# Per-layer value count, fused residual-update and split loop, and layout of the dt transposes

A Trainium2 kernel in raw Bass, reviewed for correctness before it was run.

## The reference

~~~python
import math
import jax, jax.numpy as jnp
from jax import lax
import numpy as np
D_MODEL = 1024
BATCH = 1
SEQ = 256
DEPTH = 2
DEC_BATCH = 8
DEC_SEQ = 8
PAST_LEN = 2048
PAGE_SIZE = 128
N_META = 16
SSD_EXPAND = 2
D_INNER = SSD_EXPAND * D_MODEL
HEAD_DIM = 64
N_HEADS = D_INNER // HEAD_DIM
N_GROUPS = 4
D_STATE = 128
CONV_K = 4
CONV_DIM = D_INNER + 2 * N_GROUPS * D_STATE
CHUNK = 128
POOL_WINDOWS = (2, 4, 8, 16)
N_POOL_GROUPS = 4
POOL_DIM = D_MODEL
POOL_GROUP_DIM = POOL_DIM // N_POOL_GROUPS
MAX_WIN = 16
D_FF = ((8 * D_MODEL // 3 + 127) // 128) * 128
IN_COLS = D_INNER + CONV_DIM + N_HEADS + POOL_DIM + 2 * D_MODEL
EPS = 1e-6
kernel_name = 'hybrid_ssd_pool_macaron_decode_step'
def rmsnorm(x, g):
    xf = x.astype(jnp.float32)
    out = xf * lax.rsqrt(jnp.mean(xf * xf, axis=-1, keepdims=True) + EPS) * g.astype(jnp.float32)
    return out.astype(x.dtype)
def swiglu(h, w_in, w_out):
    gate, up = jnp.split(h @ w_in, 2, axis=-1)
    return (jax.nn.silu(gate) * up) @ w_out
def depthwise_causal_conv(full, w, b):
    c = full.shape[-1]
    out = lax.conv_general_dilated(full, w[:, None, :].astype(full.dtype), window_strides=(1,), padding='VALID',
                                   dimension_numbers=('NWC', 'WIO', 'NWC'), feature_group_count=c)
    return out + b.astype(full.dtype)
def ssd_scan(xh, dt, a_neg, bm, cm, init, front, chunk):
    b, t, h, p = xh.shape
    g, n = bm.shape[2], bm.shape[3]
    r = h // g
    back = (-(front + t)) % chunk
    def pad(v):
        return jnp.pad(v, [(0, 0), (front, back)] + [(0, 0)] * (v.ndim - 2))
    xh, dt, bm, cm = pad(xh), pad(dt), pad(bm), pad(cm)
    nc = (front + t + back) // chunk
    xc = xh.reshape(b, nc, chunk, g, r, p)
    dtc = dt.reshape(b, nc, chunk, g, r)
    bc = bm.reshape(b, nc, chunk, g, n)
    cc = cm.reshape(b, nc, chunk, g, n)
    acum = jnp.cumsum(dtc * a_neg.reshape(g, r), axis=2)
    xdt = xc * dtc[..., None]
    causal = jnp.tril(jnp.ones((chunk, chunk), dtype=bool))[:, :, None, None]
    seg = acum[:, :, :, None] - acum[:, :, None, :]
    lmat = jnp.exp(jnp.where(causal, seg, -jnp.inf))
    cb = jnp.einsum('bcign,bcjgn->bcijg', cc, bc)
    y_intra = jnp.einsum('bcijgr,bcjgrp->bcigrp', cb[..., None] * lmat, xdt)
    decay_end = jnp.exp(acum[:, :, -1:] - acum)
    cs = jnp.einsum('bcjgn,bcjgrp->bcgrpn', bc, xdt * decay_end[..., None])
    chunk_decay = jnp.exp(acum[:, :, -1])
    def step(s, inp):
        cs_c, d_c = inp
        return s * d_c[..., None, None] + cs_c, s
    final, prev = lax.scan(step, init.reshape(b, g, r, p, n),
                           (jnp.moveaxis(cs, 1, 0), jnp.moveaxis(chunk_decay, 1, 0)))
    prev = jnp.moveaxis(prev, 0, 1)
    y_inter = jnp.einsum('bcign,bcgrpn->bcigrp', cc, prev) * jnp.exp(acum)[..., None]
    y = (y_intra + y_inter).reshape(b, nc * chunk, h, p)[:, front:front + t]
    return y, final.reshape(b, h, p, n)
def multiscale_pool(u, buf, pos0, w_grp, scale):
    b, t, _ = u.shape
    pw = MAX_WIN - 1
    full = jnp.concatenate([buf.astype(u.dtype), u], axis=1)
    csum = jnp.cumsum(jnp.pad(full.astype(jnp.float32), ((0, 0), (1, 0), (0, 0))), axis=1)
    pos = pos0 + jnp.arange(t)
    means = []
    for k, w in enumerate(POOL_WINDOWS):
        lo, hi = k * POOL_GROUP_DIM, (k + 1) * POOL_GROUP_DIM
        s = csum[:, pw + 1:pw + 1 + t, lo:hi] - csum[:, pw + 1 - w:pw + 1 - w + t, lo:hi]
        cnt = jnp.minimum(pos + 1, w).astype(jnp.float32)
        means.append(s / cnt[None, :, None])
    pooled = jnp.stack(means, axis=2) - u.astype(jnp.float32).reshape(b, t, N_POOL_GROUPS, POOL_GROUP_DIM)
    mixed = jnp.einsum('btgc,gcd->btgd', pooled.astype(u.dtype), w_grp).reshape(b, t, POOL_DIM) * scale
    return mixed, full[:, -pw:]
def mixer(h, ssm0, conv0, pool0, pos0, front, chunk, prm, l):
    b, t, _ = h.shape
    f32 = jnp.float32
    proj = h @ prm['w_in'][l]
    o1 = D_INNER
    o2 = o1 + CONV_DIM
    o3 = o2 + N_HEADS
    o4 = o3 + POOL_DIM
    o5 = o4 + D_MODEL
    z, xbc, dt_raw = proj[..., :o1], proj[..., o1:o2], proj[..., o2:o3]
    u, g_ssd, g_pool = proj[..., o3:o4], proj[..., o4:o5], proj[..., o5:]
    full = jnp.concatenate([conv0.astype(xbc.dtype), xbc], axis=1)
    xbc = jax.nn.silu(depthwise_causal_conv(full, prm['conv_w'][l], prm['conv_b'][l]))
    new_conv = full[:, -(CONV_K - 1):]
    gn = N_GROUPS * D_STATE
    xs = xbc[..., :D_INNER].reshape(b, t, N_HEADS, HEAD_DIM).astype(f32)
    bm = xbc[..., D_INNER:D_INNER + gn].reshape(b, t, N_GROUPS, D_STATE).astype(f32)
    cm = xbc[..., D_INNER + gn:].reshape(b, t, N_GROUPS, D_STATE).astype(f32)
    dt = jax.nn.softplus(dt_raw.astype(f32) + prm['dt_bias'][l].astype(f32))
    a_neg = -jnp.exp(prm['a_log'][l].astype(f32))
    y, new_ssm = ssd_scan(xs, dt, a_neg, bm, cm, ssm0.astype(f32), front, chunk)
    y = y + prm['d_skip'][l].astype(f32)[:, None] * xs
    y = y.reshape(b, t, D_INNER).astype(h.dtype)
    y = rmsnorm(y * jax.nn.silu(z), prm['ssd_norm'][l])
    ssd_out = y @ prm['w_ssd_branch'][l]
    pooled, new_pool = multiscale_pool(u, pool0, pos0, prm['pool_w'][l], prm['pool_scale'][l])
    pool_out = pooled @ prm['w_pool_branch'][l]
    merged = jax.nn.sigmoid(g_ssd) * ssd_out + jax.nn.sigmoid(g_pool) * pool_out
    return merged @ prm['w_out'][l], new_ssm.astype(h.dtype), new_conv, new_pool
def run_trunk(x, ssm, conv, pool, pos0, front, chunk, prm):
    new_ssm, new_conv, new_pool = [], [], []
    for l in range(DEPTH):
        f = swiglu(rmsnorm(x, prm['ln_ffn1_pre'][l]), prm['ffn1_w_in'][l], prm['ffn1_w_out'][l])
        x = x + 0.5 * rmsnorm(f, prm['ln_ffn1_post'][l])
        m, s, c, p = mixer(rmsnorm(x, prm['ln_mix_pre'][l]), ssm[l], conv[l], pool[l], pos0, front, chunk, prm, l)
        x = x + rmsnorm(m, prm['ln_mix_post'][l])
        f = swiglu(rmsnorm(x, prm['ln_ffn2_pre'][l]), prm['ffn2_w_in'][l], prm['ffn2_w_out'][l])
        x = x + 0.5 * rmsnorm(f, prm['ln_ffn2_post'][l])
        new_ssm.append(s)
        new_conv.append(c)
        new_pool.append(p)
    return x, jnp.stack(new_ssm), jnp.stack(new_conv), jnp.stack(new_pool)
def setup_inputs(seed: int = 0) -> dict:
    key = jax.random.key(seed)
    ks = iter(jax.random.split(key, 40))
    f32 = jnp.float32
    def nrm(shape, scale):
        return jax.random.normal(next(ks), shape, f32) * scale
    def gain(width):
        return 1.0 + nrm((DEPTH, width), 0.05)
    x_prompt = nrm((BATCH, SEQ, D_MODEL), 1.0)
    x_sample = nrm((DEC_BATCH, DEC_SEQ, D_MODEL), 1.0)
    state_ssm = nrm((DEPTH, DEC_BATCH, N_HEADS, HEAD_DIM, D_STATE), 0.1)
    state_conv = nrm((DEPTH, DEC_BATCH, CONV_K - 1, CONV_DIM), 1.0)
    state_pool = nrm((DEPTH, DEC_BATCH, MAX_WIN - 1, POOL_DIM), 1.0)
    meta_tokens = nrm((N_META, D_MODEL), 1.0)
    ln_ffn1_pre = gain(D_MODEL)
    ln_ffn1_post = gain(D_MODEL)
    ffn1_w_in = nrm((DEPTH, D_MODEL, 2 * D_FF), D_MODEL ** -0.5)
    ffn1_w_out = nrm((DEPTH, D_FF, D_MODEL), D_FF ** -0.5)
    ln_mix_pre = gain(D_MODEL)
    ln_mix_post = gain(D_MODEL)
    w_in = nrm((DEPTH, D_MODEL, IN_COLS), D_MODEL ** -0.5)
    conv_w = nrm((DEPTH, CONV_K, CONV_DIM), CONV_K ** -0.5)
    conv_b = nrm((DEPTH, CONV_DIM), 0.02)
    dt0 = jnp.exp(jax.random.uniform(next(ks), (DEPTH, N_HEADS), f32, math.log(1e-3), math.log(1e-1)))
    dt_bias = dt0 + jnp.log(-jnp.expm1(-dt0))
    a_log = jnp.log(jax.random.uniform(next(ks), (DEPTH, N_HEADS), f32, 1.0, 16.0))
    d_skip = 1.0 + nrm((DEPTH, N_HEADS), 0.1)
    ssd_norm = gain(D_INNER)
    w_ssd_branch = nrm((DEPTH, D_INNER, D_MODEL), D_INNER ** -0.5)
    pool_w = nrm((DEPTH, N_POOL_GROUPS, POOL_GROUP_DIM, POOL_GROUP_DIM), POOL_GROUP_DIM ** -0.5)
    pool_scale = gain(POOL_DIM)
    w_pool_branch = nrm((DEPTH, POOL_DIM, D_MODEL), POOL_DIM ** -0.5)
    w_out = nrm((DEPTH, D_MODEL, D_MODEL), D_MODEL ** -0.5)
    ln_ffn2_pre = gain(D_MODEL)
    ln_ffn2_post = gain(D_MODEL)
    ffn2_w_in = nrm((DEPTH, D_MODEL, 2 * D_FF), D_MODEL ** -0.5)
    ffn2_w_out = nrm((DEPTH, D_FF, D_MODEL), D_FF ** -0.5)
    return {'x_prompt': x_prompt, 'x_sample': x_sample, 'state_ssm': state_ssm, 'state_conv': state_conv,
            'state_pool': state_pool, 'meta_tokens': meta_tokens, 'ln_ffn1_pre': ln_ffn1_pre,
            'ln_ffn1_post': ln_ffn1_post, 'ffn1_w_in': ffn1_w_in, 'ffn1_w_out': ffn1_w_out,
            'ln_mix_pre': ln_mix_pre, 'ln_mix_post': ln_mix_post, 'w_in': w_in, 'conv_w': conv_w,
            'conv_b': conv_b, 'dt_bias': dt_bias, 'a_log': a_log, 'd_skip': d_skip, 'ssd_norm': ssd_norm,
            'w_ssd_branch': w_ssd_branch, 'pool_w': pool_w, 'pool_scale': pool_scale,
            'w_pool_branch': w_pool_branch, 'w_out': w_out, 'ln_ffn2_pre': ln_ffn2_pre,
            'ln_ffn2_post': ln_ffn2_post, 'ffn2_w_in': ffn2_w_in, 'ffn2_w_out': ffn2_w_out}
def reference(x_prompt, x_sample, state_ssm, state_conv, state_pool, meta_tokens, ln_ffn1_pre, ln_ffn1_post,
              ffn1_w_in, ffn1_w_out, ln_mix_pre, ln_mix_post, w_in, conv_w, conv_b, dt_bias, a_log, d_skip,
              ssd_norm, w_ssd_branch, pool_w, pool_scale, w_pool_branch, w_out, ln_ffn2_pre, ln_ffn2_post,
              ffn2_w_in, ffn2_w_out):
    prm = dict(ln_ffn1_pre=ln_ffn1_pre, ln_ffn1_post=ln_ffn1_post, ffn1_w_in=ffn1_w_in, ffn1_w_out=ffn1_w_out,
               ln_mix_pre=ln_mix_pre, ln_mix_post=ln_mix_post, w_in=w_in, conv_w=conv_w, conv_b=conv_b,
               dt_bias=dt_bias, a_log=a_log, d_skip=d_skip, ssd_norm=ssd_norm, w_ssd_branch=w_ssd_branch,
               pool_w=pool_w, pool_scale=pool_scale, w_pool_branch=w_pool_branch, w_out=w_out,
               ln_ffn2_pre=ln_ffn2_pre, ln_ffn2_post=ln_ffn2_post, ffn2_w_in=ffn2_w_in, ffn2_w_out=ffn2_w_out)
    bp = x_prompt.shape[0]
    dtype = x_prompt.dtype
    meta = jnp.broadcast_to(meta_tokens.astype(dtype)[None], (bp, N_META, D_MODEL))
    xp = jnp.concatenate([meta, x_prompt], axis=1)
    ssm_z = jnp.zeros((DEPTH, bp, N_HEADS, HEAD_DIM, D_STATE), dtype)
    conv_z = jnp.zeros((DEPTH, bp, CONV_K - 1, CONV_DIM), dtype)
    pool_z = jnp.zeros((DEPTH, bp, MAX_WIN - 1, POOL_DIM), dtype)
    front = (-N_META) % CHUNK
    yp, ssm_p, conv_p, pool_p = run_trunk(xp, ssm_z, conv_z, pool_z, 0, front, CHUNK, prm)
    y_prompt = yp[:, N_META:]
    sample_chunk = min(CHUNK, x_sample.shape[1])
    y_sample, ssm_s, conv_s, pool_s = run_trunk(x_sample, state_ssm, state_conv, state_pool, PAST_LEN, 0,
                                                sample_chunk, prm)
    return (y_prompt, y_sample, ssm_p, conv_p, pool_p, ssm_s, conv_s, pool_s)
_drawn_inputs = setup_inputs
def setup_inputs(seed=0):
    import zlib
    import numpy as np
    out = dict(_drawn_inputs(seed))
    spreads = {}
    factors = {}
    for name, (base, spread) in spreads.items():
        noise = np.random.default_rng([zlib.crc32(name.encode()), seed]).standard_normal(out[name].shape)
        drawn = base * np.exp(spread * noise) if base else spread * noise
        out[name] = __import__('jax').numpy.asarray(drawn.astype(out[name].dtype))
    for name, factor in factors.items():
        out[name] = (out[name] * factor).astype(out[name].dtype)
    return out
~~~

## The kernel before

This version failed with a data race:

~~~text
RaceCondition: Single-core race (core 0)
READ(alo) without proper synchronization with prior op WRITE(alo) which is DVE instruction #146, but this READ is only synchronized with DVE instructions through #145.
Prior Instruction I-2915 : DVE TensorScalarPtr wait:S[hi_part_ready]>=R[DVE_tmp_2903] out=[dt.float32r@alo_set+2352:[[2688, 128], [1, 336]]] in=[dt.float32@x_set+2352:[[2688, 128], [1, 336]], dt.float32@par_set:R[DVE_tmp_2911][[544, 128], [1, 1]], dt.float32@ahi_set+2352:[[2688, 128], [1, 336]]] op0=AluOpType.mult reverse0=False op1=AluOpType.subtract reverse1=False apply_transpose=False is_tensor_scalar_addr=False is_scalar_tensor_tensor=True is_tensor_tensor_scan=False negate_second_output=False  update:S[a_tile_ready]++1
Current Instruction I-5855 :  PE Matmult out=[dt.float32@gb0_set:[[512, 128], [1, 336]]] in=[dt.float32r@alo_set+2352:[[2688, 128], [1, 336]], dt.float32r@whi_set+896:[[4096, 128], [1, 128]]] start_tensor_calc=False stop_tensor_calc=False tile_size=(128, 128) tile_position=(0, 0) 
~~~

Parts that the change does not touch are left out, as marked.

~~~python
from contextlib import ExitStack
import concourse.bass as bass
from concourse import mybir
from concourse.alu_op_type import AluOpType as ALU
ACT = mybir.ActivationFunctionType
F32 = mybir.dt.float32
F32R = mybir.dt.float32r
P = 128
D_MODEL, D_FF, D_INNER, DEPTH = 1024, 2816, 2048, 2
N_HEADS, HEAD_DIM, N_GROUPS, D_STATE = 32, 64, 4, 128
SEQS, STEPS, N_META, SEQ = 8, 8, 16, 256
CONV_K, MAX_WIN = 4, 16
EPS = 1e-6
KD, KF, KI = D_MODEL // P, D_FF // P, D_INNER // P
SAMPLE = SEQS * STEPS
T = SAMPLE + N_META + SEQ
CHUNKS = [(0, SAMPLE + N_META), (SAMPLE + N_META, P), (SAMPLE + N_META + P, P)]
NXBC = KI + 2 * N_GROUPS
HIST = CONV_K - 1
CSTRIDE = STEPS + HIST
CW = SEQS * CSTRIDE + HIST + N_META + SEQ
CP = SEQS * CSTRIDE
PHIST = MAX_WIN - 1
PSTRIDE = STEPS + PHIST
PW = SEQS * PSTRIDE + PHIST + N_META + SEQ
PP = SEQS * PSTRIDE
CKEEP = HIST * (SEQS + 1)
PKEEP = PHIST * (SEQS + 1)
UT = 8
RING = 4
OUT_UNITS = 3
AHEAD = 2
G_F1A, G_F1B, G_MA, G_MB, G_F2A, G_F2B = (KD * i for i in range(6))
G_SSD = 6 * KD
G_D = G_SSD + KI
G_PS = G_D + KI
G_CB = G_PS + KD
G_CW = G_CB + NXBC
G_DTB = G_CW + CONV_K * NXBC
G_AL = G_DTB + N_HEADS
NPAR = G_AL + N_HEADS
C_ID = 0
C_TRI1 = C_ID + P
C_TRI0 = C_TRI1 + P
C_LAT1 = C_TRI0 + P
C_LAT0 = C_LAT1 + P
C_ONE = C_LAT0 + P
C_META = C_ONE + P
C_SEL = C_META + P
C_BLK = C_SEL + N_HEADS
C_CNT = C_BLK + SEQS
NCON = C_CNT + 4 * PHIST
N_G = 2 * (2 * KF + KD) + 1 + 2 * N_GROUPS + 2 * KI + 3 * KD + KD + 2 * KD + KD
N_A = 3 * KD
N_B = 2 * KF + KI + 3 * KD
N_HI = N_A + N_B
N_VAL = 2 * KF + KI + 2 * KD + 4 * KD
N_GATE = 2 * KF + KI + 2 * KD
N_SQ = 3 * KD + 3 * KD + KI
N_SUM = 3 * KD
N_XSUM = 3 * (KD - 1)
N_STAT = 7
N_PBT = 2
ST_F1A, ST_F1B, ST_MA, ST_Y, ST_MB, ST_F2A, ST_F2B = range(N_STAT)
V_F1, V_X1, V_Y = KD, KD + KF, 2 * KD + KF
V_U = V_Y + KI
V_MG, V_X2, V_F2 = V_U + KD, V_U + 2 * KD, V_U + 3 * KD
H_F1, H_X1, H_Y = KD, KD + KF, 2 * KD + KF
H_U = H_Y + KI
H_PW, H_MG, H_X2, H_F2 = (H_U + KD * i for i in range(1, 5))
S_F1, S_X1, S_Y = KD, 2 * KD, 3 * KD
S_WO, S_X2, S_F2 = (S_Y + KI + KD * i for i in range(3))
MASKED = -30000.0
PW_UNITS = (2, 1, 1)
PHASES = {
    "f1i": (2 * KF, 2 * KF), "f1o": (OUT_UNITS * KD, KD), "dt": (1, 1), "bc": (2 * N_GROUPS, 2 * N_GROUPS),
    "ssd": (2 * KI, 2 * KI), "mix": (4 * KD, 3 * KD), "pw": (len(PW_UNITS), KD),
    "pbr": (2 * KD, 2 * KD), "wo": (KD, KD), "f2i": (2 * KF, 2 * KF), "f2o": (OUT_UNITS * KD, KD),
}
U0, M0 = {}, {}
UNITS = N_M = 0
for _name, (_u, _m) in PHASES.items():
    U0[_name], M0[_name] = UNITS, N_M
    UNITS, N_M = UNITS + _u, N_M + _m
assert N_M == N_G and UNITS % RING == 0
def z_at(t, last):
    return 2 * t + (1 if last else 2)
def slot_of(phase, n):
    return (U0[phase] + n) % RING
XS_BANK, Z_BANK = 1, 0
U_BANK, GATE_BANK, SB_BANK = 1, 2, 3
SO = SEQS * P + P
DK = 3 * N_HEADS
# ... lines 94 to 100 left out
def build(nc, x_in, wts, par_in, con_in, own_dram, cst_in, pst_in, ssm_in, y_out, ssm_out, conv_out, pool_out):
    with ExitStack() as ctx:
        def sb(name, shape, dt=F32):
            return ctx.enter_context(nc.sbuf_tensor(name, shape, dt))
        def sem(name):
            return ctx.enter_context(nc.semaphore(name))
        align = 32
        b_at = -(-nc.sbuf_base // align) * align
        bhi = sb("bhi", [P, KF, T], F32R)
        blo = sb("blo", [P, KF, T], F32R)
        tail_at = [b_at + KI * T * 4, b_at + (KF + KI) * T * 4]
        tail = [nc.alloc_sbuf_tensor_at(f"tail{i}", [P, (KF - KI) * T], F32, offset=o) for i, o in enumerate(tail_at)]
        x = sb("x", [P, KD, T])
# ... lines 114 to 185 left out
        gb = [ctx.enter_context(nc.psum_tensor(f"gb{i}", [P, 512], F32)) for i in range(RING)]
        kb = [ctx.enter_context(nc.psum_tensor(f"kb{i}", [P, 512], F32)) for i in range(4)]
# ... lines 188 to 243 left out
        s_out = sem("y_stored")
        def cc(c, n=P, rows=P):
            return con[0:rows, c:c + n]
        def tri(c):
# ... lines 248 to 250 left out
        def _(sp_):
            sp_.dma_start(x[:, :, :], x_in).then_inc(s_in, 16)
            sp_.dma_start(par[:, :, :], par_in).then_inc(s_in, 16)
            sp_.dma_start(con[:, :], con_in).then_inc(s_in, 16)
            sp_.dma_start(own_in, own_dram).then_inc(s_in, 16)
# ... lines 256 to 268 left out
        def _(pool):
# ... lines 270 to 284 left out
            def sum_x(L, u, n, s0):
                ahead(L, u)
                for k in range(1, KD):
                    pool.wait_ge(sq_done, L * N_SQ + s0 + k + 1)
                    if k == 1:
                        pool.tensor_tensor(acc[:, :], sq[:, 0, :], sq[:, 1, :], ALU.add).then_inc(x_sum, 1)
                        ahead(L, u + 1)
                    else:
                        pool.wait_ge(x_sum, L * N_XSUM + n * (KD - 1) + k - 1)
                        pool.tensor_tensor(acc[:, :], acc[:, :], sq[:, k % RING, :], ALU.add).then_inc(x_sum, 1)
            def ssd_step(L, t, q, last):
                u = U0["ssd"] + 2 * t
# ... lines 297 to 321 left out
        def _(act):
# ... lines 323 to 336 left out
            def root(L, n):
                act.wait_ge(stat_full, L * N_STAT + n + 1)
                e = 1 if n in (ST_F1B, ST_F2B) else 0
                scale = (4.0 if e else 1.0) / (D_INNER if n == ST_Y else D_MODEL)
                act.activation(kb[0][:, 0:T], kb[0][:, 0:T], ACT.Sqrt, bias=eps[:, e:e + 1], scale=scale).then_inc(sd_done, 1)
            def split_x(L, gain, n, v0, phase):
                ahead(L, phase, 0)
                for k in range(KD):
                    act.wait_ge(val_in, L * N_VAL + v0 + k + 1)
                    act.activation(ahi[:, k, :], x[:, k, :], ACT.Copy, scale=par[:, L, gain + k:gain + k + 1]).then_inc(hi_done, 1)
                    if k >= RING:
                        act.wait_ge(x_sum, L * N_XSUM + n * (KD - 1) + max(1, k - RING))
# ... lines 349 to 351 left out
            def ffn_in(L, ph_, v0):
                m0 = M0[ph_]
                def group(i, first):
                    for q in range(2):
                        if not (first and q == 0):
                            ahead(L, ph_, 2 * q, RING * i)
                        act.wait_ge(g_out, L * N_G + m0 + RING * i + 2 * q + 1 + RING)
                        act.activation(t_b[:, 2 * q, :], t_a[:, 2 * q, :], ACT.Silu).then_inc(gate_done, 1)
                        if not (first and q == 0):
                            ahead(L, ph_, 2 * q + 1, RING * i)
                        act.wait_ge(val_in, L * N_VAL + v0 + 2 * i + q + 1)
                        act.activation(bhi[:, 2 * i + q, :], t_b[:, 2 * q + 1, :], ACT.Copy).then_inc(hi_done, 1)
                group(0, True)
# ... lines 365 to 392 left out
            def ssd_step(L, t, q, last):
# ... lines 394 to 402 left out
                if not last:
                    exp_l(L, t + 1)
                act.wait_ge(val_in, L * N_VAL + V_Y + t + 1)
                if not last:
                    exp_e()
                    act.wait_ge(st_dec, L * KI + t + 1)
                    load_states(L, t + 1)
                act.activation(bhi[:, t, :], t_a[:, 3, :], ACT.Copy, scale=par[:, L, bass.ds(G_SSD + t, 1)]).then_inc(hi_done, 1)
                act.activation(sq[:, 0, :], t_a[:, 3, :], ACT.Square).then_inc(sq_done, 1)
                act.wait_ge(so_done, L * KI + t + 1)
                act.dma_start(ssm_out[L * KI + t, :, :], so).then_inc(so_free, 16)
            def load_states(L, t):
                act.dma_start(st[:, :], ssm_in[L * KI + t, :, :]).then_inc(st_landed, 16)
            def evict_bt(L, g):
                act.wait_ge(bt_full, L * N_GROUPS + g + 1)
                act.activation(bt[:, g, :, :].rearrange("p c n -> p (c n)"), kb[g % 2][:, 0:3 * P], ACT.Copy).then_inc(bt_free, 1)
            for s in range(AHEAD):
                act.wait_ge(w_landed[s], 16)
                split(s, s)
            act.wait_ge(s_eps, 1)
            with act.Fori(0, DEPTH) as L:
# ... lines 424 to 431 left out
                for c in range(2 * N_GROUPS):
                    ahead(L, "dt", c + 2)
                    if c == 1:
                        act.activation(ea[:, :], par[:, L, G_AL:G_AL + N_HEADS], ACT.Exp)
                        act.wait_ge(dt_a, L * 2 + 1)
                        act.activation(sp[:, 2, :], sp[:, 1, :], ACT.Exp, scale=-1.0).then_inc(dt_b, 1)
                    if c == 2:
                        act.wait_ge(dt_a, L * 2 + 2)
                        act.activation(sp[:, 4, :], sp[:, 3, :], ACT.Ln).then_inc(dt_b, 1)
                    if c == 2 * N_GROUPS - 1:
                        act.wait_ge(cum_full, L + 1)
                        act.activation(dec[:, :], kb[3][:, 0:2 * DK + SEQS * N_HEADS], ACT.Exp).then_inc(dec_done, 1)
                    silu_xbc(L, c, bc[:, c, :])
                    store_conv_rows(L, c)
# ... lines 446 to 460 left out
                def gate(m, first):
# ... lines 462 to 466 left out
                    act.wait_ge(g_out, L * N_G + M0["mix"] + 3 * m + 2 + RING)
                    act.activation(t_b[:, 0, :], t_a[:, 0, :], ACT.Sigmoid).then_inc(gate_done, 1)
                    ahead(L, "mix", 3, 4 * m)
                gate(0, True)
# ... lines 471 to 475 left out
                for k in range(KD):
                    act.wait_ge(val_in, L * N_VAL + V_U + k + 1)
                    act.activation(bhi[:, k, :], pooled[:, k, :], ACT.Copy).then_inc(hi_done, 1)
                g = 0
                for n, groups in enumerate(PW_UNITS):
                    ahead(L, "pw", n)
                    for m in range(2 * g, 2 * (g + groups)):
                        act.wait_ge(g_full, L * N_G + M0["pw"] + m + 1)
                        act.activation(bhi[:, KD + m, :], gb[m % RING][:, 0:T], ACT.Copy,
                                       scale=par[:, L, G_PS + m:G_PS + m + 1]).then_inc(hi_done, 1)
                    g += groups
                with act.Fori(0, KD // 2) as i:
                    for j in range(2):
                        ahead(L, "pbr", 2 * j, RING * i)
                        act.wait_ge(g_out, L * N_G + M0["pbr"] + RING * i + 2 * j + 1 + RING)
                        act.activation(t_b[:, 2 * j, :], t_a[:, 2 * j, :], ACT.Sigmoid).then_inc(gate_done, 1)
                        ahead(L, "pbr", 2 * j + 1, RING * i)
                        act.wait_ge(val_in, L * N_VAL + V_MG + 2 * i + j + 1)
                        act.activation(bhi[:, 2 * i + j, :], t_b[:, 2 * j + 1, :], ACT.Copy).then_inc(hi_done, 1)
                out_squares(L, "wo", 1)
# ... lines 496 to 500 left out
                root(L, ST_F2B)
            act.wait_ge(val_in, DEPTH * N_VAL + KD)
            act.dma_start(y_out, x[:, :, :]).then_inc(s_out, 16)
            act.wait_ge(s_out, 16)
# ... lines 505 to 508 left out
        def _(dve):
            dve.sem_inc(g_out, RING)
            dve.sem_inc(s_hfree, 1)
            dve.sem_inc(cso_free, 16)
            dve.sem_inc(so_free, 16)
            dve.memset(eps[:, 0:1], EPS)
            dve.memset(eps[:, 1:2], 4 * EPS).then_inc(s_eps, 1)
            dve.memset(ztile[:, :], 0.0)
            dve.memset(xp[:, :], 0.0)
            dve.memset(ss[:, :].bitcast(F32), 1.0)
            dve.memset(lst[:, :].bitcast(F32), 1.0).then_inc(consts, 1)
            dve.wait_ge(s_in, 64)
            dve.sem_inc(val_in, KD)
            def pcol(L, c):
                return par[:, L, bass.ds(c, 1)]
            def inverse(L, n, dst):
                dve.wait_ge(sd_done, L * N_STAT + n + 1)
                dve.reciprocal(dst[:, :], kb[0][:, 0:T])
                dve.drain()
            def clear_acc():
                dve.memset(acc[:, :], 0.0)
                dve.drain()
            def split_tile(L, k, gain, h0):
                dve.wait_ge(hi_done, L * N_HI + h0 + k + 1)
                dve.scalar_tensor_tensor(alo[:, k, :], x[:, k, :], pcol(L, gain + k), ahi[:, k, :].bitcast(F32),
                                         ALU.mult, ALU.subtract).then_inc(a_done, 1)
            def update_x(L, gain, nxt=None):
                lag = 2
                for s in range(KD + (lag + 1 if nxt else 1)):
                    if s < KD:
                        dve.scalar_tensor_tensor(t_a[:, s % RING, :], fo[:, s, :], pcol(L, gain + s), rpost[:, :], ALU.mult, ALU.mult)
                    if 1 <= s <= KD:
                        dve.tensor_tensor(x[:, s - 1, :], x[:, s - 1, :], t_a[:, (s - 1) % RING, :], ALU.add).then_inc(val_in, 1)
                    if nxt and s > lag:
                        split_tile(L, s - lag - 1, *nxt)
                    dve.drain()
                if nxt:
                    split_tile(L, KD - 1, *nxt)
                    dve.drain()
            def ffn_in(L, ph_, h0, gt0):
                m0 = M0[ph_]
                with dve.Fori(0, KF // 2) as i:
                    for q in range(2):
                        for part in range(2):
                            r = 2 * q + part
                            dve.wait_ge(g_full, L * N_G + m0 + RING * i + r + 1)
                            dve.tensor_tensor(t_a[:, r, :], gb[r][:, 0:T], rpre[:, :], ALU.mult).then_inc(g_out, 1)
                        dve.drain()
                        dve.wait_ge(gate_done, L * N_GATE + gt0 + 2 * i + q + 1)
                        dve.tensor_tensor(t_b[:, 2 * q + 1, :], t_a[:, 2 * q + 1, :], t_b[:, 2 * q, :], ALU.mult).then_inc(val_in, 1)
                        dve.wait_ge(hi_done, L * N_HI + h0 + 2 * i + q + 1)
                        dve.tensor_tensor(blo[:, 2 * i + q, :], t_b[:, 2 * q + 1, :], bhi[:, 2 * i + q, :].bitcast(F32),
                                          ALU.subtract).then_inc(b_done, 1)
            def out_tiles(L, ph_, s0):
                clear_acc()
                with dve.Fori(0, KD // RING) as i:
                    for j in range(RING):
                        dve.wait_ge(g_full, L * N_G + M0[ph_] + RING * i + j + 1)
                        dve.tensor_copy(fo[:, RING * i + j, :], gb[j][:, 0:T]).then_inc(g_out, 1)
                        dve.wait_ge(sq_done, L * N_SQ + s0 + RING * i + j + 1)
                        dve.tensor_tensor(acc[:, :], acc[:, :], sq[:, j, :], ALU.add).then_inc(sum_done, 1)
                        dve.drain()
            def conv(L, c, m, bank):
                dve.wait_ge(g_full, L * N_G + m + 1)
                dve.wait_ge(cso_free, 16 * (L * NXBC + c + 1))
                h3 = seqs(xp[:, 0:CP], CSTRIDE)
                dve.tensor_copy(h3[:, :, 0:HIST], seqs(cst[:, c, :], HIST))
                dve.tensor_tensor(h3[:, :, HIST:CSTRIDE], seqs(gb[bank][:, 0:SAMPLE], STEPS), seqs(rpre[:, 0:SAMPLE], STEPS), ALU.mult)
                dve.tensor_tensor(xp[:, CP + HIST:CW], gb[bank][:, SAMPLE:T], rpre[:, SAMPLE:T], ALU.mult).then_inc(g_out, 1)
                dve.drain()
                dve.tensor_copy(seqs(cso[:, 0:SEQS * HIST], HIST), h3[:, :, STEPS:CSTRIDE])
                dve.tensor_copy(cso[:, SEQS * HIST:CKEEP], xp[:, CW - HIST:CW]).then_inc(cso_done, 1)
                n = CW - HIST
                dve.wait_ge(xbc_done, L * NXBC + c + 1)
                dve.tensor_scalar(cv[:, :], xp[:, 0:n], pcol(L, G_CW + CONV_K * c), None, ALU.mult)
                for k in range(1, CONV_K):
                    dve.drain()
                    ins = dve.scalar_tensor_tensor(cv[:, :], xp[:, k:k + n], pcol(L, G_CW + CONV_K * c + k), cv[:, :], ALU.mult, ALU.add)
                ins.then_inc(cv_in, 1)
            def group(g):
# ... lines 589 to 592 left out
            def ssd_step(L, t, q, g, last):
# ... lines 594 to 599 left out
                dve.wait_ge(xt_full, kt + 1)
                xt = kb[0][:, 0:3 * P].rearrange("p (c h d) -> p c h d", c=3, h=2)
                v = [b[:, :, :].rearrange("p c (h d) -> p c h d", h=2) for b in (xdt, xdec)]
                dve.tensor_tensor(v[0], xt, heads(dt[:, :, bass.ds(2 * t, 2)]), ALU.mult)
# ... lines 604 to 609 left out
                dve.wait_ge(so_free, 16 * kt + 16)
                dve.tensor_copy(pst[:, 0, :], kb[3][:, 0:P])
                dve.drain()
                for c, dst in ((1, pst[:, 1, :]), (2, so[:, SEQS * P:SO])):
                    for h in range(2):
                        cols = slice(h * HEAD_DIM, (h + 1) * HEAD_DIM)
                        ins = dve.scalar_tensor_tensor(dst[:, cols], pst[:, c - 1, cols], dec[:, bass.ds(DK + c * N_HEADS + 2 * t + h, 1)],
                                                       kb[3][:, c * P + h * HEAD_DIM:c * P + (h + 1) * HEAD_DIM], ALU.mult, ALU.add)
                    if c == 1:
                        dve.drain()
# ... lines 620 to 624 left out
                dve.wait_ge(y_full, kt + 1)
                dve.tensor_tensor(t_a[:, 0, :], kb[1][:, 0:T], eab[:, :], ALU.mult)
                dve.drain()
                dve.tensor_tensor(t_a[:, 1, :], kb[0][:, 0:T], t_a[:, 0, :], ALU.add)
                dve.drain()
                dve.scalar_tensor_tensor(t_a[:, 2, :], xs[:, q, :], pcol(L, G_D + t), t_a[:, 1, :], ALU.mult, ALU.add)
                dve.drain()
                dve.wait_ge(gate_done, L * N_GATE + KF + t + 1)
                dve.tensor_tensor(t_a[:, 3, :], t_a[:, 2, :], t_b[:, 0, :], ALU.mult).then_inc(val_in, 1)
                dve.wait_ge(st_dec, kt + 1)
                dve.wait_ge(su_full, kt + 1)
                for b in range(2):
                    cols = slice(b * 4 * P, (b + 1) * 4 * P)
                    ins = dve.tensor_tensor(so[:, cols], so[:, cols], kb[2 + b][:, :], ALU.add)
                ins.then_inc(so_done, 1)
                dve.wait_ge(hi_done, L * N_HI + H_Y + t + 1)
                dve.wait_ge(sq_done, L * N_SQ + S_Y + t + 1)
                dve.tensor_tensor(acc[:, :], acc[:, :], sq[:, 0, :], ALU.add)
                dve.scalar_tensor_tensor(blo[:, t, :], t_a[:, 3, :], pcol(L, G_SSD + t), bhi[:, t, :].bitcast(F32),
                                         ALU.mult, ALU.subtract).then_inc(b_done, 1)
                dve.drain()
            with dve.Fori(0, DEPTH) as L:
                for k in range(KD):
                    split_tile(L, k, G_F1A, 0)
                inverse(L, ST_F1A, rpre)
                ffn_in(L, "f1i", H_F1, 0)
                out_tiles(L, "f1o", S_F1)
                inverse(L, ST_F1B, rpost)
                update_x(L, G_F1B, (G_MA, H_X1))
                inverse(L, ST_MA, rpre)
                dve.wait_ge(g_full, L * N_G + M0["dt"] + 1)
                dve.tensor_tensor(t_a[:, 0, :], gb[0][:, 0:T], rpre[:, :], ALU.mult).then_inc(g_out, 1)
                dve.drain()
                dve.sem_inc(dt_raw, 1)
                def dt_1():
                    dve.wait_ge(dt_full, L + 1)
                    for c in range(3):
                        cols = slice(c * N_HEADS, (c + 1) * N_HEADS)
                        dve.tensor_tensor(sp[:, 0, cols], kb[1][:, cols], par[:, L, G_DTB:G_DTB + N_HEADS], ALU.add)
                    dve.drain()
                    dve.scalar_tensor_tensor(sp[:, 1, :], sp[:, 0, :], -1.0, sp[:, 0, :], ALU.mult, ALU.max).then_inc(dt_a, 1)
                def dt_2():
                    dve.wait_ge(dt_b, L * N_PBT + 1)
                    dve.tensor_scalar(sp[:, 3, :], sp[:, 2, :], 1.0, None, ALU.add).then_inc(dt_a, 1)
                    dve.drain()
                    dve.tensor_scalar(sp[:, 5, :], sp[:, 3, :], -1.0, 1e-30, ALU.add, ALU.add)
                    dve.drain()
                    dve.reciprocal(sp[:, 1, :], sp[:, 5, :])
                    dve.drain()
                def dt_3():
                    dve.wait_ge(dt_b, L * N_PBT + 2)
                    dve.tensor_scalar(sp[:, 5, :], sp[:, 4, :], 1e-30, None, ALU.add)
                    dve.drain()
                    dve.tensor_tensor(sp[:, 1, :], sp[:, 1, :], sp[:, 5, :], ALU.mult)
                    dve.drain()
                    dve.tensor_tensor(sp[:, 1, :], sp[:, 1, :], sp[:, 2, :], ALU.mult)
                    dve.drain()
                    dtf = dt[:, :, :].rearrange("p c h -> p (c h)")
                    dve.scalar_tensor_tensor(dtf, sp[:, 0, :], 0.0, sp[:, 1, :], ALU.max, ALU.add)
                    dve.drain()
                    for c in range(3):
                        ins = dve.scalar_tensor_tensor(a4[:, c, :, :], rep(dt[:, c, :], 4, 1), -1.0, rep(ea[:, :], 4, 1), ALU.mult, ALU.mult)
                    ins.then_inc(a4_done, 1)
                def rows():
                    dve.wait_ge(cum_full, L + 1)
                    cum = kb[2]
                    dve.tensor_copy(ss[0:64, :], cum[0:64, 0:T])
                    dve.tensor_copy(lst[96:128, :], cum[96:128, 0:T])
                    dve.tensor_scalar(lst[64:96, :], cum[64:96, 0:T], -1.0, None, ALU.mult)
                    dve.drain()
                    dve.tensor_tensor(ss[32:64, :], cum[32:64, 0:T], ss[32:64, :].bitcast(F32), ALU.subtract)
                    dve.tensor_tensor(lst[96:128, :], lst[96:128, :].bitcast(F32), cum[96:128, 0:T], ALU.subtract).then_inc(ss_done, 1)
                between = {0: dt_1, 1: dt_2, 2: dt_3, N_GROUPS + 2: rows}
                for c in range(2 * N_GROUPS):
                    conv(L, c, M0["bc"] + c, (1 + c) % RING)
# ... lines 700 to 702 left out
                for g in range(N_GROUPS):
                    dve.wait_ge(cb_full, L * N_GROUPS + g + 1)
                    dve.tensor_copy(cb[:, g, :], kb[g][:, 0:T]).then_inc(cb_free, 1)
                dve.wait_ge(dec_done, L + 1)
                dve.wait_ge(bt_free, (L + 1) * N_GROUPS)
# ... lines 708 to 723 left out
                for k in range(KD):
# ... lines 725 to 737 left out
                    dve.wait_ge(g_full, L * N_G + m + 2)
                    dve.tensor_tensor(t_a[:, 0, :], gb[GATE_BANK][:, 0:T], rpre[:, :], ALU.mult).then_inc(g_out, 1)
                    src, done = b, 0
                    for lvl in range(w + 1):
# ... lines 742 to 756 left out
                    dve.wait_ge(g_full, L * N_G + m + 3)
                    dve.tensor_tensor(t_a[:, 1, :], gb[SB_BANK][:, 0:T], rpost[:, :], ALU.mult).then_inc(g_out, 1)
                    dve.drain()
                    dve.wait_ge(gate_done, L * N_GATE + KF + KI + k + 1)
                    dve.tensor_tensor(fo[:, k, :], t_a[:, 1, :], t_b[:, 0, :], ALU.mult)
                    dve.drain()
# ... lines 763 to 772 left out
                with dve.Fori(0, KD // 2) as i:
                    for j in range(2):
                        m, r = M0["pbr"] + RING * i + 2 * j, 2 * j
                        dve.wait_ge(g_full, L * N_G + m + 1)
                        dve.tensor_tensor(t_a[:, r, :], gb[r][:, 0:T], rpre[:, :], ALU.mult).then_inc(g_out, 1)
                        dve.wait_ge(gate_done, L * N_GATE + KF + KI + KD + 2 * i + j + 1)
                        dve.wait_ge(g_full, L * N_G + m + 2)
                        dve.tensor_tensor(t_a[:, r + 1, :], gb[r + 1][:, 0:T], t_b[:, r, :], ALU.mult).then_inc(g_out, 1)
                        dve.drain()
                        dve.tensor_tensor(t_b[:, r + 1, :], t_a[:, r + 1, :], fo[:, 2 * i + j, :], ALU.add).then_inc(val_in, 1)
                        dve.wait_ge(hi_done, L * N_HI + H_MG + 2 * i + j + 1)
                        dve.tensor_tensor(blo[:, 2 * i + j, :], t_b[:, r + 1, :], bhi[:, 2 * i + j, :].bitcast(F32),
# ... lines 785 to 795 left out
        def _(pe):
# ... lines 797 to 816 left out
            def mean(L, n):
                pe.matmul(kb[0][:, 0:T], cc(C_ONE), acc[:, :], start=True, stop=True).then_inc(stat_full, 1)
            def first_units(L, phase, a0, n, stat):
                u, m = U0[phase], M0[phase]
# ... lines 821 to 842 left out
            def ffn(L, p, a0, b0, n, n_in, n_out):
# ... lines 844 to 847 left out
                with pe.Fori(0, KD // RING) as i:
                    for j in range(RING):
                        room(L, M0[p + "o"] + RING * i + j)
                        for s in range(OUT_UNITS):
                            c = OUT_UNITS * j + s
                            pe.wait_ge(b_done, L * N_B + b0 + min(KF, UT * (s + 1)))
                            unit(L, U0[p + "o"] + OUT_UNITS * RING * i + c, c % RING, j, bhi, blo, UT * s, s == 0, s == OUT_UNITS - 1,
                                 min(UT, KF - UT * s))
# ... lines 856 to 871 left out
            def ssd_step(L, t, q, g, last):
                kt = L * KI + t
                n0 = CHUNKS[0][1]
                pe.wait_ge(xbc_done, L * NXBC + 2 * N_GROUPS + t + 2)
                pe.wait_ge(val_in, L * N_VAL + V_Y + t)
                for c, (c0, n) in enumerate(CHUNKS):
                    ins = pe.transpose(kb[0][:, c * P:(c + 1) * P], xs[:, q, c0:c0 + P], cc(C_ID))
                ins.then_inc(xt_full, 1)
                if not last:
                    pe.wait_ge(g_out, L * N_G + M0["ssd"] + 2 * t + 1 + RING)
                    unit(L, U0["ssd"] + 2 * t + 1, slot_of("ssd", 2 * q + 1), XS_BANK, ahi, alo, 0, True, True)
                pe.wait_ge(xd_done, kt + 1)
                pe.wait_ge(b_done, L * N_B + KF + t)
                for c, rows in ((0, slice(SAMPLE, n0)), (1, slice(0, P)), (2, slice(0, P))):
                    ins = pe.matmul(kb[3][:, c * P:(c + 1) * P], bcur[rows, c, :], xdec[rows, c, :], start=True, stop=True)
                ins.then_inc(cs_full, 1)
                pe.wait_ge(m_done, kt + 1)
                for h in range(2):
                    ch = slice(h * HEAD_DIM, (h + 1) * HEAD_DIM)
                    for c, (c0, n) in enumerate(CHUNKS):
                        rhs = lx0[0:n0, h, :] if c == 0 else lx[:, ((c - 1) * 2 + h) * P:((c - 1) * 2 + h + 1) * P]
                        pe.matmul(kb[0][ch, c0:c0 + n], xdt[0:n, c, ch], rhs, start=True, stop=True)
                if not last:
                    pe.wait_ge(e_exp, kt + 1)
                    log_l(L, t + 1)
                if last:
                    pe.wait_ge(g_out, L * N_G + M0["ssd"] + 2 * t + 1 + RING)
                unit(L, U0["ssd"] + z_at(t, last), slot_of("ssd", z_at(q + 2, last)), Z_BANK, ahi, alo, 0, True, True)
                pe.wait_ge(p_done, kt + 1)
                pe.wait_ge(st_landed, 16 * (L * KI + t) + 16)
                cg = N_GROUPS + g
                for b in range(SEQS):
                    c = slice(b * STEPS, (b + 1) * STEPS)
                    pe.matmul(kb[1][:, c], st[:, b * P:(b + 1) * P], bc[:, cg, c], start=True, stop=True)
                pe.matmul(kb[1][:, SAMPLE:n0], ztile[:, :], bc[:, cg, SAMPLE:n0], start=True, stop=True)
                for c in (1, 2):
                    c0, n = CHUNKS[c]
                    ins = pe.matmul(kb[1][:, c0:c0 + n], pst[:, c - 1, :], bc[:, cg, c0:c0 + n], start=True, stop=True)
                ins.then_inc(y_full, 1)
                for b in range(SEQS):
                    ins = pe.matmul(kb[2 + b // 4][:, (b % 4) * P:(b % 4 + 1) * P], bm[:, b, :], xdec[0:SAMPLE, 0, :], start=True, stop=True)
                ins.then_inc(su_full, 1)
            with pe.Fori(0, DEPTH) as L:
                ffn(L, "f1", 0, 0, 0, ST_F1A, ST_F1B)
                first_units(L, "dt", KD, 1, ST_MA)
                def from_bc(c):
                    from_a(L, U0["bc"] + c, slot_of("bc", c), M0["bc"] + c, (1 + c) % RING)
                def b_token_major(g):
                    pe.wait_ge(xbc_done, L * NXBC + g + 2)
                    if g >= 2:
                        pe.wait_ge(bt_free, L * N_GROUPS + g - 1)
                    for c, (c0, n) in enumerate(CHUNKS):
                        ins = pe.transpose(kb[g % 2][:, c * P:(c + 1) * P], bc[:, g, c0:c0 + P], cc(C_ID))
                    ins.then_inc(bt_full, 1)
                for c in range(N_GROUPS - 1, N_GROUPS + 2):
                    from_bc(c)
                    if c == N_GROUPS - 1:
                        pe.wait_ge(dt_raw, L + 1)
                        for k, (c0, n) in enumerate(CHUNKS):
                            ins = pe.transpose(kb[1][:, k * N_HEADS:(k + 1) * N_HEADS], t_a[0:N_HEADS, 0, c0:c0 + P], cc(C_ID, N_HEADS, N_HEADS))
                        ins.then_inc(dt_full, 1)
                b_token_major(0)
                from_bc(N_GROUPS + 2)
                pe.wait_ge(a4_done, L + 1)
                for c, (c0, n) in enumerate(CHUNKS):
                    pe.matmul(kb[2][:, c0:c0 + n], a4[0:n, c, :, :].rearrange("p r h -> p (r h)"), cc(tri(c), n, n), start=True, stop=True)
                    pe.matmul(kb[3][:, c * N_HEADS:(c + 1) * N_HEADS], cc(C_LAT0 if c == 0 else C_LAT1, P, n), a4[0:n, c, 0, :], start=True, stop=True)
                    pe.matmul(kb[3][:, DK + c * N_HEADS:DK + (c + 1) * N_HEADS], cc(C_META if c == 0 else C_ONE, P, n), a4[0:n, c, 0, :], start=True, stop=True)
                for b in range(SEQS):
                    ins = pe.matmul(kb[3][:, 2 * DK + b * N_HEADS:2 * DK + (b + 1) * N_HEADS], con[0:SAMPLE, C_BLK + b:C_BLK + b + 1].broadcast_to([SAMPLE, P]),
                                    a4[0:SAMPLE, 0, 0, :], start=True, stop=True)
                ins.then_inc(cum_full, 1)
                b_token_major(1)
                from_bc(N_GROUPS + 3)
                b_token_major(2)
                from_a(L, U0["ssd"], slot_of("ssd", 0), M0["ssd"], XS_BANK)
                b_token_major(3)
                pe.wait_ge(ss_done, L + 1)
                pe.wait_ge(dec_done, L + 1)
                for g in range(N_GROUPS):
                    pe.wait_ge(xbc_done, L * NXBC + N_GROUPS + g + 2)
                    if g < 2:
                        pe.wait_ge(bt_free, L * N_GROUPS + g + 3)
                    for c, (c0, n) in enumerate(CHUNKS):
                        ins = pe.matmul(kb[g][:, c0:c0 + n], bc[:, g, c0:c0 + P], bc[:, N_GROUPS + g, c0:c0 + n], start=True, stop=True)
                    ins.then_inc(cb_full, 1)
                pe.wait_ge(cb_free, (L + 1) * N_GROUPS)
                log_l(L, 0)
                with pe.Fori(0, KI // 2 - 1) as i:
                    for q in range(2):
                        ssd_step(L, 2 * i + q, q, i // 2, False)
                for q in range(2):
                    ssd_step(L, KI - 2 + q, q, N_GROUPS - 1, q == 1)
                def mix(k, first):
                    for n, bank in ((0, U_BANK), (1, GATE_BANK)):
                        room(L, M0["mix"] + 3 * k + n, 3)
                        unit(L, U0["mix"] + 4 * k + n, slot_of("mix", n), bank, ahi, alo, 0, True, True)
                    if first:
                        pe.wait_ge(b_done, L * N_B + KF + KI)
                        mean(L, ST_Y)
                    room(L, M0["mix"] + 3 * k + 2, 3)
# ... lines 973 to 978 left out
                for n, groups in enumerate(PW_UNITS):
                    for h in range(groups):
                        pe.wait_ge(b_done, L * N_B + KF + KI + 2 * (g + 1))
                        for mm in range(2):
                            m = 2 * g + mm
# ... lines 984 to 986 left out
                with pe.Fori(0, KD // 2) as i:
                    for j in range(2):
                        from_a(L, U0["pbr"] + RING * i + 2 * j, 2 * j, M0["pbr"] + RING * i + 2 * j, 2 * j)
                        room(L, M0["pbr"] + RING * i + 2 * j + 1)
                        pe.wait_ge(b_done, L * N_B + KF + KI + 2 * KD)
                        unit(L, U0["pbr"] + RING * i + 2 * j + 1, 2 * j + 1, 2 * j + 1, bhi, blo, KD, True, True)
                with pe.Fori(0, KD // RING) as i:
                    for s in range(RING):
                        pe.wait_ge(b_done, L * N_B + KF + KI + 3 * KD)
                        room(L, M0["wo"] + RING * i + s)
                        unit(L, U0["wo"] + RING * i + s, s, s, bhi, blo, 0, True, True)
# ... lines 998 to 1000 left out
def kernel(**inputs):
# ... lines 1002 to 1044 left out
    wts = np.ascontiguousarray(wts.transpose(0, 1, 3, 2, 4)).reshape(DEPTH * UNITS, P, UT * P)
    def cols(v, n):
        return v.reshape(DEPTH, n, P).transpose(2, 0, 1)
    def conv_order(v):
# ... lines 1049 to 1097 left out
    aps = [nc.dram_tensor(k, v.shape, F32, kind="ExternalInput").ap() for k, v in arrays.items()]
    aps += [nc.dram_tensor(k, s, F32, kind="ExternalOutput").ap() for k, s in outs.items()]
# ... lines 1100 to 1111 left out
~~~

## The change

The residual update that also splits the new x for the next projection should split each of the eight tiles exactly once. The per-layer stride of the value semaphore is brought in line with the increments the vector engine makes in one layer. The dt projection is transposed as full 128x128 blocks, one 128-column block of `kb[1]` per chunk, and the softplus stage reads the first 32 columns of each block.

~~~diff
--- before.py
+++ after.py
@@ -53,9 +53,9 @@
 N_G = 2 * (2 * KF + KD) + 1 + 2 * N_GROUPS + 2 * KI + 3 * KD + KD + 2 * KD + KD
 N_A = 3 * KD
 N_B = 2 * KF + KI + 3 * KD
 N_HI = N_A + N_B
-N_VAL = 2 * KF + KI + 2 * KD + 4 * KD
+N_VAL = 2 * KF + KI + 5 * KD
 N_GATE = 2 * KF + KI + 2 * KD
 N_SQ = 3 * KD + 3 * KD + KI
 N_SUM = 3 * KD
 N_XSUM = 3 * (KD - 1)
@@ -541,11 +541,8 @@
                         dve.tensor_tensor(x[:, s - 1, :], x[:, s - 1, :], t_a[:, (s - 1) % RING, :], ALU.add).then_inc(val_in, 1)
                     if nxt and s > lag:
                         split_tile(L, s - lag - 1, *nxt)
                     dve.drain()
-                if nxt:
-                    split_tile(L, KD - 1, *nxt)
-                    dve.drain()
             def ffn_in(L, ph_, h0, gt0):
                 m0 = M0[ph_]
                 with dve.Fori(0, KF // 2) as i:
                     for q in range(2):
@@ -659,9 +656,9 @@
                 def dt_1():
                     dve.wait_ge(dt_full, L + 1)
                     for c in range(3):
                         cols = slice(c * N_HEADS, (c + 1) * N_HEADS)
-                        dve.tensor_tensor(sp[:, 0, cols], kb[1][:, cols], par[:, L, G_DTB:G_DTB + N_HEADS], ALU.add)
+                        dve.tensor_tensor(sp[:, 0, cols], kb[1][:, c * P:c * P + N_HEADS], par[:, L, G_DTB:G_DTB + N_HEADS], ALU.add)
                     dve.drain()
                     dve.scalar_tensor_tensor(sp[:, 1, :], sp[:, 0, :], -1.0, sp[:, 0, :], ALU.mult, ALU.max).then_inc(dt_a, 1)
                 def dt_2():
                     dve.wait_ge(dt_b, L * N_PBT + 1)
@@ -927,9 +924,9 @@
                     from_bc(c)
                     if c == N_GROUPS - 1:
                         pe.wait_ge(dt_raw, L + 1)
                         for k, (c0, n) in enumerate(CHUNKS):
-                            ins = pe.transpose(kb[1][:, k * N_HEADS:(k + 1) * N_HEADS], t_a[0:N_HEADS, 0, c0:c0 + P], cc(C_ID, N_HEADS, N_HEADS))
+                            ins = pe.transpose(kb[1][:, k * P:(k + 1) * P], t_a[:, 0, c0:c0 + P], cc(C_ID))
                         ins.then_inc(dt_full, 1)
                 b_token_major(0)
                 from_bc(N_GROUPS + 2)
                 pe.wait_ge(a4_done, L + 1)
~~~

## The check

The check is the build for the chip, then a run in the instruction-level simulator with its race detector on. The run must end, and the outputs must be finite and agree with the reference within bounds. The ways it can end:

A. it passes
B. a data race: two accesses to the same memory (SBUF, PSUM or DRAM) that nothing orders, a PSUM bank conflict among them
C. a semaphore race: a wait that different increments can meet, or an increment or clear that is not ordered with a wait and can change what the wait sees
D. deadlock or hang: instructions wait on each other for ever, whether the build finds the cycle, the simulator stops, or the run times out
E. NaN or inf turns up in an output or on the way
F. wrong values: finite, but they differ from the reference by more than the check allows
G. a read of memory that was never written or still holds another tile's data, or an access out of bounds
H. the build refuses the kernel: no space, an operand or instruction that the hardware rules do not allow, or a check of the builder such as low-precision accumulation
I. the chip stops the program with an error

## The review, before the run

**The reported race on `alo`.** In `update_x` with `nxt`, `s` runs over `range(KD + lag + 1)`, which is 0..10. `split_tile(L, s - lag - 1, ...)` fires for s = 3..10, so it covers tiles 0..7. The removed tail split tile 7 a second time and raised `a_done` a ninth time. PE released its k = 7 read on the eighth increment, and the ninth write was unordered against it. Now there are 8 splits for F1A, 8 for MA and 8 for F2A, which equals `N_A = 3 * KD`. Tile 7 of x is written at s = 8 and split at s = 10, with a `dve.drain()` between. The loop's own drain follows the last split.

**`val_in` counts.** `dve.sem_inc(val_in, KD)` seeds the count. One layer then adds KF (f1), KD (x1), KI (y), KD (pooled), KD (merged), KD (x2), KF (f2) and KD (x for the next layer). That is `2 * KF + KI + 5 * KD`.
- The offsets agree: `V_F2 = V_U + 3 * KD`, and adding KF gives the same total.
- The pw stage waits on `g_full`, not `val_in`, so no sixth KD exists.
- ACT's last wait, `DEPTH * N_VAL + KD`, equals seed plus two layers. The old stride would have asked for 16 more than ever arrive.

**dt transposes.**
- Input: `t_a[:, 0, :]` is written on all 128 partitions from `gb[0][:, 0:T]`. The race message shows that matmul output covering 128 partitions. Columns run 0:128, 80:208 and 208:336, all inside T = 336.
- Producer order: the tensor_tensor, a drain, `dve.sem_inc(dt_raw, 1)`, then `pe.wait_ge(dt_raw, L + 1)`.
- Output: columns 0:384 of a 512-column bank. `dt_1` reads `c * P : c * P + N_HEADS`, which matches the new placement. No other visible code reads the old 32-column placement.
- Reuse of `kb[1]`: `b_token_major(1)` follows `pe.wait_ge(a4_done, L + 1)`, which DVE raises in `dt_3`, after `dt_1` has drained. In layer 1 the earlier reader is the `kb[1]` read in `ssd_step`, long ordered by `b_done`.
- Reuse of `t_a[:, 0, :]`: the next DVE write is in `ssd_step`, behind `y_full`, which PE raises later in its own order.
- Each transpose is complete in itself, so clearing written bits in the bank loses no sum.

**Deadlock around dt.** ACT at c = 1 waits on `dt_a`, which needs the transposes, which sit behind `from_bc(3)`, that is unit dt+4. `ahead(L, "dt", 2)` at c = 0 should supply that unit with `AHEAD = 2`, and the `gb[0]` it needs is freed by the dt eviction. `dt_2` and `dt_3` follow conv 1 and conv 2. No cycle is visible.

**Other counts.**
- `N_HI = 2KF + KI + 6KD` equals `H_F2 + KF`.
- `N_SQ = 6KD + KI` equals `S_F2 + KD`.
- `N_GATE` equals KF + KI + KD + KD + KF.
- The SSD unit order xs0, xs1, z0, ..., z15 gives 32 units. The wait `M0["ssd"] + 2 * t + 1 + RING` covers the eviction of both xs(t) and z(t-1).
- The single-slot `sq[:, 0, :]` in `ssd_step` is safe: ACT's next write follows a `val_in` that DVE raises after adding the previous square.

**Numerics.** Softplus uses ln(1+e)·e/((1+e)-1) with 1e-30 guards, so it stays finite when e underflows. The padded dt columns do not enter `sp`.

**Least trusted place.** The earlier run stopped at the first dt matmul, so everything after it in this version is unproved by that run. The pooled and pw hand-over deserves the least trust. ACT writes `bhi[:, k, :]` for pooled while PE may still be reading the y tiles for the last mix unit, and the wait that should hold it off lies in lines not shown. The pw eviction reads one bank from ACT, presumably followed by DVE. The visible offsets (`H_PW`, and `b_done` at `KF + KI + 2 * KD`) are consistent.

Chances: A 58%, B 14%, C 3%, D 9%, E 2%, F 8%, G 3%, H 2%, I 1%.

Forecast: A

## The result

The version passed the check.

## Why

**What the earlier run decides.** The reported write is at `alo_set+2352`. With 336 columns per tile, 2352 = 7 × 336, so it is tile 7. The instruction number can be counted from the visible vector code, leaving out waits, drains and `sem_inc`:
- 6 memsets, 8 splits and 1 reciprocal make 15.
- `ffn_in` has 8 instructions per trip over 11 trips, which is 88 and brings the count to 103.
- `out_tiles` has 1 memset and 16 others, which brings it to 120, and one more reciprocal makes 121.
- The loop of `update_x` has 8 multiplies, 8 adds and 8 splits, which brings it to 145.

Instruction #145 is therefore the loop's own split of tile 7. Instruction #146 is the tail `split_tile(L, KD - 1, *nxt)`. The message says the read is synchronised only through #145, so the tail was the unordered write. The reader multiplies `whi_set+896`, which is weight slot 0, tile 7, into `gb0`. That fits the dt unit, since `U0["dt"]` is 68 and 68 % 4 is 0.

**Why the fused loop is enough.** `range(KD + (lag + 1 if nxt else 1))` gives s = 0..10, and `if nxt and s > lag:` fires for s = 3..10, so tiles 0..7 are each split once. Tile 7 of `x` is written at s = 8 and split at s = 10, with `dve.drain()` between. If the range ended one step earlier without the tail, tile 7 would get no split and PE would lack an `a_done` increment.

The earlier contents of `alo` are also safe to overwrite. DVE passes the `g_full` waits for the f1o outputs first, and PE issues those matmuls after its f1i reads.

**`val_in`.** One layer adds 2·22 + 16 + 5·8 = 100, on top of a seed of 8. The new `N_VAL` is 100 and the old one was 108. After layer 0 the count stands at 108. With stride 100, layer 1's first eight values lie at 101..108 and are already there.

With stride 108, ACT's first wait in layer 1 would need 109. The next increment comes only after DVE has passed `dve.wait_ge(hi_done, ...)`, which that ACT work must raise. That would be a deadlock (not run, because the race stopped the earlier version first). It assumes the F1A split uses offset 0, which `V_F1 = KD` implies.

**dt transposes.** Writer and reader changed together: PE fills `kb[1][:, k * P:(k + 1) * P]` and DVE reads `kb[1][:, c * P:c * P + N_HEADS]`. Had only the writer moved, chunks 1 and 2 would have been read from columns 32..95 of chunk 0's block, giving wrong values (not run).

The source `t_a[:, 0, :]` is written on all partitions, drained, and then announced by `dve.sem_inc(dt_raw, 1)`. DVE's read of `kb[1]` precedes `a4_done`. PE waits for that with `pe.wait_ge(a4_done, L + 1)` before `b_token_major(1)` writes the bank again.

**What stays open.** The earlier run stopped before the dt transposes, so nothing shows whether the old 32-column layout failed. Several waits, among them PE's on `a_done` and those around the last mix unit and the pw hand-over, are in lines left out. Apart from the race message, which shows that the reported read was ordered through #145, the pass is the only evidence for them. The margin to the bounds is not shown.

## On a chip

The pass does not show how close a chip's Sqrt, Exp, Ln, Silu and Sigmoid come to the reference: the Trainium skill's page "ScalarE: Activation LUTs" says these are piecewise cubics fitted to per-function error budgets, with a loose one for sqrt. Nothing shown says whether the simulator evaluates the same tables, and no run on a chip is shown.

## The review in hindsight

The forecast was right. Two counts decided it: "`split_tile(L, s - lag - 1, ...)` fires for s = 3..10, so it covers tiles 0..7", and the sum of `val_in` increments per layer, which met the new stride and the last wait exactly. Checking both sides of the moved dt columns closed the third edit.

One step was stated rather than shown, and loosely, since the reported matmul reads tile 7 with `start_tensor_calc=False` and so is not the first of its unit: "The earlier run stopped at the first dt matmul". Slot 0 and `gb0` alone do not prove it, because `U0["f2i"]` is 168 and that phase also starts in slot 0. Counting DVE instructions to 145 and 146 would have placed the write in the first `update_x` of layer 0 and tied it to the removed tail.

A smaller gap concerns the transpose. It now takes 128 partitions against a full identity, so the 96 partitions beyond the heads take part in the operation. The review checked that they are written and that their columns do not enter `sp`, but not that their values are finite. The host code that would show this is left out, and the run found no trouble.

## What to carry to other kernels

When a pipelined loop with a lag also has a tail, list which index each trip handles: an item done twice raises the semaphore once too often, and a reader released by the first increment can race with the second write. Use the instruction numbers in a race message by counting the engine's instructions up to them, since that can separate two identical-looking writes. When one fault stops a run early, recount every per-layer stride against its increments for the second trip, because a run that stopped in the first trip says nothing about them. When a layout in PSUM moves, check the writer's and the reader's column formulas side by side.
